# A change to a kernel

A Trainium2 kernel in Tile. Each change is traced through the code before it is run; then its result is given, and at the end why.

## The inputs

From the reference program:

~~~python
D_MODEL = 1024
BATCH = 1
SEQ = 1024
DEPTH = 1
DEC_BATCH = 1
DEC_SEQ = 1024
PAST_LEN = 128
N_META = 16
GRID_W = 64
HEAD_DIM = 64
N_Q_HEADS = 8
N_KV_HEADS = 2
ATTN_WIDTH = N_Q_HEADS * HEAD_DIM
KV_WIDTH = N_KV_HEADS * HEAD_DIM
LRU_WIDTH = D_MODEL - ATTN_WIDTH
LRU_BLOCKS = 8
LRU_BLOCK_W = LRU_WIDTH // LRU_BLOCKS
IN_WIDTH = ATTN_WIDTH + 2 * KV_WIDTH + 2 * LRU_WIDTH
CONV_W = 4
CONV_LEFT = 2
LRU_C = 8.0
ROPE_AXIS_DIM = HEAD_DIM // 2
ROPE_THETA = 10000.0
Q_BLOCK = 128
FFN_HIDDEN = -(-8 * D_MODEL // (3 * 256)) * 256
EPS = 1e-6
kernel_name = "hymba_griffin_axial_gqa_encoder"
_drawn_inputs = setup_inputs
def setup_inputs(seed: int = 0) -> dict:
    key = jax.random.key(seed)
    ks = jax.random.split(key, 24)
    f32 = jnp.float32
    nrm = lambda k, shape, scale: scale * jax.random.normal(k, shape, f32)
    gain = lambda k, shape: 1.0 + 0.02 * jax.random.normal(k, shape, f32)
    u = jax.random.uniform(ks[14], (DEPTH, 2, LRU_WIDTH), f32, minval=0.9, maxval=0.999)
    s = u ** (1.0 / LRU_C)
    lru_lam = jnp.log(s) - jnp.log1p(-s)
    return {
        "x_prompt": jax.random.normal(ks[0], (BATCH, SEQ, D_MODEL), f32),
        "x_sample": jax.random.normal(ks[1], (DEC_BATCH, DEC_SEQ, D_MODEL), f32),
        "meta_tokens": nrm(ks[2], (N_META, D_MODEL), 1.0),
        "norm_mix_g": gain(ks[3], (DEPTH, D_MODEL)),
        "w_in": nrm(ks[4], (DEPTH, D_MODEL, IN_WIDTH), D_MODEL ** -0.5),
        "q_norm_g": gain(ks[5], (DEPTH, HEAD_DIM)),
        "k_norm_g": gain(ks[6], (DEPTH, HEAD_DIM)),
        "conv_w": nrm(ks[7], (DEPTH, CONV_W, LRU_WIDTH), CONV_W ** -0.5),
        "conv_b": nrm(ks[8], (DEPTH, LRU_WIDTH), 0.01),
        "lru_w_a": nrm(ks[9], (DEPTH, 2, LRU_BLOCKS, LRU_BLOCK_W, LRU_BLOCK_W), LRU_BLOCK_W ** -0.5),
        "lru_b_a": nrm(ks[10], (DEPTH, 2, LRU_WIDTH), 0.01),
        "lru_w_x": nrm(ks[11], (DEPTH, 2, LRU_BLOCKS, LRU_BLOCK_W, LRU_BLOCK_W), LRU_BLOCK_W ** -0.5),
        "lru_b_x": nrm(ks[12], (DEPTH, 2, LRU_WIDTH), 0.01),
        "lru_lam": lru_lam,
        "attn_out_g": gain(ks[15], (DEPTH, ATTN_WIDTH)),
        "lru_out_g": gain(ks[16], (DEPTH, LRU_WIDTH)),
        "w_out": nrm(ks[17], (DEPTH, D_MODEL, D_MODEL), D_MODEL ** -0.5),
        "norm_ffn_g": gain(ks[18], (DEPTH, D_MODEL)),
        "w_gate_up": nrm(ks[19], (DEPTH, D_MODEL, 2 * FFN_HIDDEN), D_MODEL ** -0.5),
        "w_down": nrm(ks[20], (DEPTH, FFN_HIDDEN, D_MODEL), FFN_HIDDEN ** -0.5),
        "final_norm_g": gain(ks[21], (D_MODEL,)),
    }
def setup_inputs(seed=0):
    import zlib
    import numpy as np
    out = dict(_drawn_inputs(seed))
    spreads = {}
    factors = {'q_norm_g': 4.66,
     'k_norm_g': 4.675,
     'lru_b_a': 21.95,
     'lru_b_x': 8.0,
     'attn_out_g': 14.993,
     'lru_out_g': 15.025,
     'norm_ffn_g': 5.18,
     'final_norm_g': 7.489}
    for name, (base, spread) in spreads.items():
        noise = np.random.default_rng([zlib.crc32(name.encode()), seed]).standard_normal(out[name].shape)
        drawn = base * np.exp(spread * noise) if base else spread * noise
        out[name] = __import__('jax').numpy.asarray(drawn.astype(out[name].dtype))
    for name, factor in factors.items():
        out[name] = (out[name] * factor).astype(out[name].dtype)
    return out
~~~

## The kernel

This version passes the check below. Parts that the changes do not touch are left out, as marked.

~~~python
from contextlib import ExitStack
import concourse.bass as bass
import concourse.tile as tile
from concourse import mybir
from concourse._compat import with_exitstack
from concourse.masks import make_identity
F32 = mybir.dt.float32
F32R = mybir.dt.float32r
AF = mybir.ActivationFunctionType
ALU = mybir.AluOpType
AX = mybir.AxisListType
PSUM = bass.MemoryType.PSUM
P = 128
D = 1024
KD = D // P
NT = 1024
TT = NT // P
NM = 16
L = NT + NM
HD = 64
NH = 8
NKV = 2
LW = 512
CT = LW // P
HID = 2816
NHT = HID // P
EPS = 1e-6
LRU_C = 8.0
K_AT = 3
TK = 0.0
ROPE_GAP = 12.0
GELU_A = 0.044715
GELU_S = 0.7978845608028654
NEG = -3.0e38
def cols(ap):
    n = 1
    for d in ap.shape[1:]:
        n *= d
    return n
class Engine:
    COST = {
# ... lines 42 to 46 left out
    SYNC = 0.1
    def __init__(self, eng, kind, plan):
        self.eng, self.kind, self.plan, self.free, self.sqrt = eng, kind, plan, 0.0, False
    def __getattr__(self, op):
        fn = getattr(self.eng, op)
        def emit(*args, **kw):
            plan = self.plan
            aps = [a for a in (*args, *kw.values()) if hasattr(a, "dep_tracking_offset")]
            aps = [a[:] if not hasattr(a, "ap") else a for a in aps]
            out = kw["out"] if "out" in kw else args[0]
            out = out[:] if not hasattr(out, "ap") else out
            outs = [out] + ([kw["accum_out"]] if "accum_out" in kw else [])
            ins = [a for a in aps if not any(a is o for o in aps[:1])]
            start = plan.ready(ins, outs)
            if op == "dma_start":
# ... lines 62 to 66 left out
                return fn(*args, **kw)
            if self.kind == "pe" and plan.depth == 0:
                plan.pace(max(start, self.free))
                start = plan.ready(ins, outs)
            n = cols(out)
            cost = self.COST[self.kind](op, max(map(cols, ins)) if op == "tensor_reduce" else n, args)
            if self.kind == "act":
                cost += 0.05 * hasattr(kw.get("bias"), "ap") + 0.14 * hasattr(kw.get("scale"), "ap")
                sq = AF.Sqrt in args
                if sq != self.sqrt and (sq or op == "activation"):
                    cost += 1.28
                    self.sqrt = sq
# ... lines 79 to 88 left out
class Plan:
    LEAD = 0.3
    def __init__(self):
        self.now = self.end = self.dma = 0.0
        self.depth = 0
        self.tasks = []
        self.tiles = {}
        self.slots = {}
    @staticmethod
    def key(ap):
        dims = list(ap.ap)
        lo = ap.offset % dims[0][0] if dims[0][0] else ap.offset
        hi = lo + 1
        for st, n in dims[1:]:
            if st > 0:
                hi += st * (n - 1)
            else:
                lo += st * (n - 1)
        p0 = ap.offset // dims[0][0] if dims[0][0] else 0
        return ap.tensor, (lo, hi, p0, p0 + dims[0][1])
    def ready(self, ins, outs):
        t = 0.0
        for aps, k in ((ins, 0), (outs, 1)):
            for ap in aps:
                tile, (lo, hi, p0, p1) = self.key(ap)
                if not hasattr(tile, "cap_key"):
                    continue
                d = self.tiles.get(tile.name)
# ... lines 117 to 120 left out
                for (l, h, q0, q1), v in d.items():
                    if l < hi and lo < h and q0 < p1 and p0 < q1:
                        t = max(t, v[0], v[1] if k else 0.0)
        return t
    def done(self, ins, outs, end):
        self.end = max(self.end, end)
        for aps, k in ((ins, 1), (outs, 0)):
            for ap in aps:
                tile, iv = self.key(ap)
                if not hasattr(tile, "cap_key"):
                    continue
                v = self.tiles.setdefault(tile.name, {}).setdefault(iv, [0.0, 0.0])
                v[k] = max(v[k], end)
                self.slots[tile.cap_key] = max(self.slots.get(tile.cap_key, 0.0), end)
    def pace(self, start):
        while True:
            t = min((e[0] for e in self.tasks), default=1e9)
            if t > start:
                break
            self.now = max(self.now, t)
            self.tick()
    def spawn(self, g, wait=0.0):
        self.tasks.append([self.now + wait, g])
        return g
    def tick(self, us=0.0):
        self.now += us
        for e in list(self.tasks):
            if e[0] <= self.now + 1e-6:
                end, self.end = self.end, 0.0
                self.depth += 1
                try:
                    wait = next(e[1])
                    e[0] = max(self.now + 0.05, self.end - self.LEAD) if wait is None else self.now + wait
                except StopIteration:
                    self.tasks.remove(e)
                self.depth -= 1
                self.end = max(self.end, end)
    def live(self, *gs):
        return any(e[1] is g for e in self.tasks for g in gs)
    def wait_for(self, cond):
        while not cond():
            self.now = max(self.now, min(e[0] for e in self.tasks))
            self.tick()
    def finish(self, *gs):
        self.wait_for(lambda: not self.live(*gs))
    def drain(self):
        while self.tasks:
            self.finish(*[e[1] for e in self.tasks])
@with_exitstack
def hymba_kernel(ctx, tc, ins, outs, dbg=None):
    nc = tc.nc
    plan = Plan()
    pe, act, dve, pool = (Engine(e, k, plan) for e, k in (
        (nc.tensor, "pe"), (nc.scalar, "act"), (nc.vector, "dve"), (nc.gpsimd, "pool")))
    sync = Engine(nc.sync, "sync", plan)
    spawn, tick, live, wait_for, finish, drain = (
        plan.spawn, plan.tick, plan.live, plan.wait_for, plan.finish, plan.drain)
    sb = ctx.enter_context(tc.tile_pool(name="sb", bufs=1))
    ctx.enter_context(tc.manual_schedule())
    def slot(tag, shape, dt=F32, name=None):
        return sb.tile(shape, dt, tag=tag, name=name or tag)
    def fv(ap):
        return ap.bitcast(F32)
    def dump(name, ap):
        if dbg is not None and name in dbg:
            sync.dma_start(out=dbg[name], in_=ap)
    idf = sb.tile([P, P], F32, name="idf")
    make_identity(nc, idf)
    ones2 = sb.tile([P, 2], F32, name="ones2")
    dve.memset(ones2, 1.0)
    onec = ones2[:, 0:1]
    negh = sb.tile([P, TT], F32, name="negh")
    dve.memset(negh, -0.5)
    sm = ctx.enter_context(tc.tile_pool(name="sm", bufs=4))
    ropeC = {n: sb.tile([P, TT, HD], F32, name="ropeC" + n) for n in "qk"}
    ropeS = {n: sb.tile([P, TT, HD], F32, name="ropeS" + n) for n in "qk"}
    gk_b = sb.tile([P, HD], F32, name="gk_b")
    meta_lru = sb.tile([P, CT, NM], F32, name="meta_lru")
    convw = sb.tile([P, CT, 4], F32, name="convw")
    convb = sb.tile([P, CT], F32, name="convb")
    hb_a = sb.tile([P, 2, CT], F32, name="hb_a")
    hb_x = sb.tile([P, 2, CT], F32, name="hb_x")
    c2 = sb.tile([P, 2, CT], F32, name="c2")
    c2n = sb.tile([P, 2, CT], F32, name="c2n")
    c2d = sb.tile([P, 2, CT], F32, name="c2d")
    g_att = sb.tile([P, CT], F32, name="g_att")
    g_lru = sb.tile([P, CT], F32, name="g_lru")
    kmeta = sb.tile([NM, P], F32, name="kmeta")
    vmeta = sb.tile([NM, NKV, P], F32R, name="vmeta")
    def bcast_rows(ap, n=P):
        return ap[None, :].to_broadcast([n, ap.shape[0]])
    def setup_rope(arena):
        arena2 = slot(S_Z[2], [P, 1024], name="setup2")
        gq_b = arena[:, 0:HD]
        sync.dma_start(out=gq_b, in_=bcast_rows(ins["q_norm_g"][0]))
        sync.dma_start(out=gk_b, in_=bcast_rows(ins["k_norm_g"][0]))
        rc = arena2[:, 0:512].rearrange("p (t d) -> p t d", d=HD)
        rs = arena2[:, 512:1024].rearrange("p (t d) -> p t d", d=HD)
        sync.dma_start(out=rc, in_=ins["rope"][0].rearrange("(t p) d -> p t d", p=P))
        sync.dma_start(out=rs, in_=ins["rope"][1].rearrange("(t p) d -> p t d", p=P))
        yield 8.0
        for nm, g, scale in (("k", gk_b, 1.0), ("q", gq_b, 0.125)):
            gs = arena[:, 128:192] if nm == "q" else arena[:, 192:256]
            pool.tensor_scalar(gs, g, scale, None, ALU.mult)
            pool.tensor_tensor(ropeC[nm], rc, gs[:, None, :].to_broadcast([P, TT, HD]), ALU.mult)
            yield
            gv = gs.rearrange("p (a b c) -> p a b c", a=2, b=2)
            for a in range(2):
                for b in range(2):
                    c0 = a * 32 + b * 16
                    pool.tensor_tensor(
                        ropeS[nm][:, :, c0:c0 + 16],
                        rs[:, :, c0:c0 + 16],
                        gv[:, a, 1 - b, :][:, None, :].to_broadcast([P, TT, 16]),
                        ALU.mult,
                    )
                yield
    def setup_lru(arena):
        with nc.allow_non_contiguous_dma(reason="small per-channel parameters"):
            for j in range(4):
                sync.dma_start(out=convw[:, :, j], in_=ins["conv_w"][0, j].rearrange("(c p) -> p c", p=P))
            sync.dma_start(out=convb, in_=ins["conv_b"][0].rearrange("(c p) -> p c", p=P))
            sync.dma_start(out=g_att, in_=ins["attn_out_g"][0].rearrange("(c p) -> p c", p=P))
            sync.dma_start(out=g_lru, in_=ins["lru_out_g"][0].rearrange("(c p) -> p c", p=P))
            lam = arena[:, 256:264].rearrange("p (d c) -> p d c", d=2)
            for dst, nm in ((hb_a, "lru_b_a"), (hb_x, "lru_b_x"), (lam, "lru_lam")):
                for d in range(2):
                    sync.dma_start(out=dst[:, d, :], in_=ins[nm][0, d].rearrange("(c p) -> p c", p=P))
        yield 50.0
        dve.tensor_scalar(hb_a, hb_a, 0.5, None, ALU.mult)
        dve.tensor_scalar(hb_x, hb_x, 0.5, None, ALU.mult)
        w = lambda i: arena[:, 264 + 8 * i:272 + 8 * i].rearrange("p (d c) -> p d c", d=2)
        ab, e, t, t2, acc, mx = (w(i) for i in range(6))
        dve.scalar_tensor_tensor(ab, lam, -1.0, lam, ALU.mult, ALU.max)
        act.activation(e, ab, AF.Exp, scale=-1.0)
        dve.tensor_scalar(t, e, 2.0, None, ALU.add)
        dve.reciprocal(t, t)
        dve.tensor_tensor(t, t, e, ALU.mult)
        dve.tensor_tensor(t2, t, t, ALU.mult)
        dve.memset(acc, 1.0 / 19.0)
        for k in range(8, -1, -1):
            dve.tensor_tensor(acc, acc, t2, ALU.mult)
            dve.tensor_scalar(acc, acc, 1.0 / (2 * k + 1), None, ALU.add)
            yield 0.6
        dve.tensor_tensor(acc, acc, t, ALU.mult)
        dve.tensor_scalar(mx, lam, -1.0, 0.0, ALU.mult, ALU.max)
        dve.scalar_tensor_tensor(acc, acc, 2.0, mx, ALU.mult, ALU.add)
        dve.tensor_scalar(c2, acc, -0.5 * LRU_C, None, ALU.mult)
        dve.tensor_scalar(c2n, acc, 0.5 * LRU_C, None, ALU.mult)
        dve.tensor_scalar(c2d, acc, -1.0 * LRU_C, None, ALU.mult)
    def rstd(src_ss, n, width, cols=1):
        ms = sm.tile([P, cols], F32, tag=f"ms{cols}", name="ms")
        pool.tensor_scalar(ms[:n], src_ss, 1.0 / width, EPS, ALU.mult, ALU.add)
        r = sm.tile([P, cols], F32, tag=f"rs{cols}", name="rs")
        pool.tensor_tensor(r[:n], ms[:n], negh[:n, :cols], ALU.pow)
        return r
    class WStream:
        def __init__(self, items, lo_eng, hi_dve=False):
            self.hi_dve = hi_dve
            self.items = items
            self.n_load = 0
            self.n_split = 0
            self.raw = {}
            self.out = {}
            self.lo_eng = lo_eng
        def load(self):
            i = self.n_load
            if i >= len(self.items):
                return
            self.n_load += 1
            raw = slot(f"wr{i % 2}", [P, 4, 256], name="wraw")
            for dst, src in self.items[i]:
                sync.dma_start(out=raw[:, :, dst], in_=src)
            self.raw[i] = raw
        def split(self):
# ... lines 296 to 301 left out
            lo = slot(f"wl{i % 2}", [P, 4, 256], F32R, name="wlo")
            if self.hi_dve and 2 <= i < 10:
                dve.tensor_copy(hi, raw)
            else:
# ... lines 306 to 308 left out
        def prime(self, n_split=1):
            self.load()
            self.load()
            for _ in range(n_split):
                self.split()
        def take(self, i, ahead=True):
            if ahead:
                while self.n_split < min(i + 2, len(self.items)):
                    self.split()
                    self.load()
            return self.out.pop(i)
    def wcols(w, kh, c0, n):
        return w[kh * 512:(kh + 1) * 512, c0:c0 + n].rearrange("(k p) c -> p k c", p=P)
    def mm3(out, lh, ll, rh, rl, first, last):
        pe.matmul(out, lhsT=lh, rhs=rh, start=first, stop=False)
        pe.matmul(out, lhsT=lh, rhs=rl, start=False, stop=False)
        pe.matmul(out, lhsT=ll, rhs=rh, start=False, stop=last)
    def chain(*gs):
        for g in gs:
            yield from g
    S_Q = [f"s{i}" for i in range(4)]
    S_Z = [f"s{i}" for i in range(4, 8)]
    S_K, S_C, S_CH, S_CL, S_XIN, S_GW, S_GR = (f"s{i}" for i in range(10, 17))
# ... lines 332 to 334 left out
    def norm_task(src, dst, g_b, n):
        ss = sm.tile([P, 1], F32, tag="ss", name="ss")
        act.activation(dst[:n], src[:n], AF.Square, accum_out=ss[:n])
        yield
        r = rstd(ss[:n], n, D)
        yield
        dve.scalar_tensor_tensor(dst[:n], src[:n], r[:n], g_b[:n], ALU.mult, ALU.mult)
    def trans_half(mk, xn, xs, c0, n, hf):
        tp = mk([P, 4, P], "tp")
        for i in range(4):
            k = hf * 4 + i
            pe.transpose(tp[:, i, :n], xn[:n, k * P:(k + 1) * P], idf[:n, :n])
        hi, lo = xs[hf][:, :, c0:c0 + n], xs[2 + hf][:, :, c0:c0 + n]
        act.copy(hi, tp[:, :, :n])
        dve.tensor_tensor(lo, tp[:, :, :n], fv(hi), ALU.subtract)
    class Trunk:
        pass
    def p1_begin(T, b):
        T.x = ins["x"][b]
# ... lines 354 to 363 left out
        T.ws = WStream(items, lambda i: pool if 2 <= i else dve, True)
        T.xs = [slot(t, [P, 4, L], F32R, name="xs" + t) for t in X4]
        T.g = sm.tile([P, D], F32, tag="rope", name="gmix", bufs=1)
        T.xt = {}
        T.xn = {}
        T.xt_tags = [S_CH, S_CL] + (S_Q[0:2] if b == 0 else [])
        T.xn_tags = [S_XIN, S_GW] + (S_Q[2:4] if b == 0 else [])
        T.nbuf = len(T.xt_tags)
    def xload(T, t):
        T.xt[t] = slot(T.xt_tags[t % T.nbuf], [P, D], name="xt")
        sync.dma_start(out=T.xt[t], in_=T.x[t * P:(t + 1) * P, :])
    def xnorm(T, t):
        T.xn[t] = slot(T.xn_tags[t % T.nbuf], [P, D], name="xn")
        yield from norm_task(T.xt.pop(t), T.xn[t], T.g, P)
        if t + T.nbuf < TT:
            xload(T, t + T.nbuf)
    def xprep(T, mk, gap):
        nx = spawn(xnorm(T, 0))
        for t in range(TT):
            while live(nx):
                yield
            if t + 1 < TT:
                nx = spawn(xnorm(T, t + 1))
            for hf in range(2):
                trans_half(mk, T.xn[t], T.xs, NM + t * P, P, hf)
                yield gap
            T.ready = t + 1
    def p1(T, b):
        T.st = ExitStack()
        ps = T.ps = T.st.enter_context(tc.tile_pool(name="ps", bufs=1, space=PSUM))
        st = ExitStack()
        ps_a = st.enter_context(tc.tile_pool(name="ps_a", bufs=1, space=PSUM))
        T.tset, T.ti = (0, 1, 2), 0
        def bank(tag, shape, name):
            return (ps_a if tag[0] == "a" else ps).tile(shape, F32, tag=tag, name=name)
        def bank_t(shape, name):
            T.ti += 1
            return bank(f"t{T.tset[T.ti % len(T.tset)]}", shape, name)
        T.bank, T.bank_t = bank, bank_t
        ws, xs = T.ws, T.xs
        def xk(k):
            return xs[k // 4][:, k % 4], xs[2 + k // 4][:, k % 4]
        ktok = slot(S_K, [P, TT, P], name="ktok")
        vst = slot("V", [P, TT, NKV, P], F32R, name="vst")
        qtok = []
        def norm_rope(ps, dst, C, S, nt, H, tmp, prev, done):
            n = nt * H * HD
            while live(*prev):
                yield
            tmp = tmp()
            xnn, sq = tmp[:, 0:n], tmp[:, 512:512 + n]
            act.activation(sq.rearrange("p (t d) -> p t d", t=nt), ps, AF.Square)
            yield
            ss = sm.tile([P, nt * H], F32, tag=f"ssh{nt * H}", name="ssh")
            dve.tensor_reduce(ss.rearrange("p (t h) -> p t h", t=nt), sq.rearrange("p (t h d) -> p t h d", t=nt, d=HD),
                              AX.X, ALU.add)
            yield
            r = rstd(ss, P, HD, nt * H)
            yield
            for t in range(nt):
                dve.tensor_tensor(
                    xnn[:, t * H * HD:(t + 1) * H * HD].rearrange("p (h d) -> p h d", d=HD),
                    ps[:, t, :].rearrange("p (h d) -> p h d", d=HD),
                    r[:, t * H:(t + 1) * H][:, :, None].to_broadcast([P, H, HD]), ALU.mult)
            done.append(1)
            while b == 0 and live(rp):
                yield
            def swapped(eng, bb):
                for t in range(nt):
                    sl = slice(t * H * HD, (t + 1) * H * HD)
                    xv = xnn[:, sl].rearrange("p (h a b c) -> p h a b c", a=2, b=2, c=16)
                    sv = sq[:, sl].rearrange("p (h a b c) -> p h a b c", a=2, b=2, c=16)
                    Sv = S[:, t].rearrange("p (a b c) -> p a b c", a=2, b=2)
                    eng.tensor_tensor(
                        sv[:, :, :, bb, :], xv[:, :, :, 1 - bb, :],
                        Sv[:, :, bb, :][:, None].to_broadcast([P, H, 2, 16]), ALU.mult)
            swapped(dve, 1)
            yield
            pool.tensor_tensor(
                dst.rearrange("p t (h d) -> p t h d", d=HD), xnn.rearrange("p (t h d) -> p t h d", t=nt, d=HD),
                C[:, :, None, :].to_broadcast([P, nt, H, HD]), ALU.mult)
            swapped(pool, 0)
            yield
            dve.tensor_tensor(dst, dst, sq.rearrange("p (t d) -> p t d", t=nt), ALU.add)
            done.append(2)
        r_tasks, r_done, live_c = [], {}, {}
        def rope_tmp(tag):
            return lambda: slot(tag, [P, D], name="ropet")
        def q_post(ps, t, qc):
            act.copy(qtok[t // 2][:, :, qc * 256:qc * 256 + 256], ps)
            r_done[(qc, t)] = [1]
            yield
        def q_rope(qc, t, tmp):
            dst = qtok[t // 2][:, :, qc * 256:qc * 256 + 256]
            yield from norm_rope(dst, dst, ropeC["q"][:, t:t + 2, :], ropeS["q"][:, t:t + 2, :], 2, 4,
                                 tmp, [], r_done[(qc, t)])
        def q_ropes():
            while (0, 0) not in r_done:
                yield
            yield from q_rope(0, 0, rope_tmp(S_GR))
            while live(*lru_tasks):
                yield
            for qc, t in ((1, 0), (0, 2), (1, 2), (0, 4), (1, 4), (0, 6), (1, 6)):
                while (qc, t) not in r_done:
                    yield
                yield from q_rope(qc, t, lambda: sm.tile([P, D], F32, tag="rope", name="ropet", bufs=1))
                yield ROPE_GAP
        def kv_post(ps, t, nt, tmp, prev):
            vs = ps[:, :, 128:256].rearrange("p t (v d) -> p t v d", v=NKV)
            act.copy(vst[:, t:t + nt, :, 0:HD], vs)
            yield
            dve.tensor_tensor(vst[:, t:t + nt, :, HD:P], vs, fv(vst[:, t:t + nt, :, 0:HD]), ALU.subtract)
            yield from norm_rope(ps[:, :, 0:128], ktok[:, t:t + nt, :], ropeC["k"][:, t:t + nt, :],
                                 ropeS["k"][:, t:t + nt, :], nt, NKV, tmp, prev,
                                 r_done.setdefault(t, []))
        def kv_meta_post(kp):
            vs = kp[:, 128:256].rearrange("p (v d) -> p v d", v=NKV)
            act.copy(vmeta[:, :, 0:HD], vs)
            yield
            dve.tensor_tensor(vmeta[:, :, HD:P], vs, fv(vmeta[:, :, 0:HD]), ALU.subtract)
            tmp = slot(S_Z[2], [P, 512], name="ropem")[:NM, 0:256]
            act.copy(tmp[:, 128:256], kp[:, 0:128])
            act.activation(tmp[:, 0:128], tmp[:, 128:256], AF.Square)
            yield
            ss = sm.tile([P, NKV], F32, tag="ssh2", name="ssh")
            dve.tensor_reduce(ss[:NM], tmp[:, 0:128].rearrange("p (h d) -> p h d", d=HD), AX.X, ALU.add)
            yield
            r = rstd(ss[:NM], NM, HD, NKV)
            yield
            for v in range(NKV):
                dve.scalar_tensor_tensor(
                    kmeta[:, v * HD:(v + 1) * HD], tmp[:, 128 + v * HD:128 + (v + 1) * HD],
                    r[:NM, v:v + 1], gk_b[:NM], ALU.mult, ALU.mult)
        def conv_done(ct):
            wait_for(lambda: ct in live_c)
            finish(live_c[ct])
        def tok_half(ps, c0, n, wh, wl, hf, first, last):
            for k in range(4):
                xh, xl = xk(hf * 4 + k)
                mm3(ps, xh[:, c0:c0 + n], xl[:, c0:c0 + n], wh[:, k, :], wl[:, k, :],
                    first and k == 0, last and k == 3)
        def q_mm(qc, wbase, order, ready):
            banks = []
            for kh in range(2):
                wh, wl = ws.take(wbase + kh)
                for t in range(TT):
                    i = t // 2
                    if kh == 0 and t % 2 == 0:
                        ready(order[i])
                        banks.append(bank(order[i], [P, 2, 256], "qp"))
                    tok_half(banks[i][:, t % 2, :], NM + t * P, P, wh, wl, kh,
                             kh == 0 and t % 2 == 0, kh == 1 and t % 2 == 1)
                    if t % 2 == 1 and kh == 1:
                        if not qtok:
                            wait_for(lambda: CT - 1 in live_g)
                            qtok.extend(slot(S_Q[i], [P, 2, 512], name=f"qtok{i}") for i in range(4))
                        spawn(q_post(banks[i], t - 1, qc))
                    tick()
                    yield kh, t
        w0, w1 = ws.take(0, False), ws.take(1, False)
        def xm_task():
            xm = slot(S_C, [P, D], name="xm")
            xmn = slot("H", [P, D], name="xmn")
            sync.dma_start(out=xm[:NM], in_=ins["meta_tokens"])
            yield 6.0
            yield from norm_task(xm, xmn, T.g, NM)
            yield
            for hf in range(2):
                trans_half(bank_t, xmn, xs, 0, NM, hf)
        if b == 0:
            nx = T.nx
            xm = spawn(xm_task(), 40.0)
            setup = slot(S_Z[3], [P, 1024], name="setup")
            rp, lr = spawn(setup_rope(setup)), spawn(setup_lru(setup), 20.0)
        for t in range(TT + 1):
            if b == 0 and t + 2 < TT:
                nx.append(spawn(xnorm(T, t + 2)))
            if b == 0 and t < TT:
                finish(nx[t])
            if t > 2:
                wait_for(lambda: r_done.get(t - 3))
            if t:
                kp = bank(f"d{t % 2}", [P, 1, 256], "qp0")
            for hf in range(2):
                if b == 0 and t < TT:
                    trans_half(bank_t, T.xn[t], xs, NM + t * P, P, hf)
                tick()
                if t:
                    tok_half(kp[:, 0], NM + (t - 1) * P, P, *(w0, w1)[hf], hf, hf == 0, hf == 1)
                tick()
            if t:
                r_tasks.append(spawn(kv_post(kp, t - 1, 1, rope_tmp(S_Z[t % 2]), r_tasks[-2:-1])))
        if b == 0:
            finish(xm)
            mp = bank("a0", [NM, 256], "mp")
            for kh in range(2):
                tok_half(mp, 0, NM, *(w0, w1)[kh], kh, kh == 0, kh == 1)
            r_tasks.append(spawn(kv_meta_post(mp)))
        r0_tasks = list(r_tasks)
        arena = T.arena = slot("H", [P, 8192], name="arena")
        z = {}
        NB_ = L + NT
        la, lv, lw = (arena[:, i * NB_:(i + 1) * NB_] for i in range(3))
        ltr = [arena[:, 3 * NB_ + 512 * i:3 * NB_ + 512 * (i + 1)] for i in range(3)]
        more = slot("s2", [P, 2, 512], name="ltr")
        ltr += [more[:, 0], more[:, 1]]
        gwr = slot(S_GR, [P, 4, P], name="gwr")
        pool.memset(gwr, 0.0)
        xins = [slot(t, [P, L + 4], name="xin") for t in ("s0", S_XIN)]
        for xin in xins:
            pool.memset(xin[:, 0:2], 0.0)
            pool.memset(xin[:, L + 2:L + 3], 0.0)
        css = [slot(t, [P, L], name="c") for t in ("s1", S_C)]
        ch = slot(S_CH, [P, L], F32R, name="ch")
        cl = slot(S_CL, [P, L], F32R, name="cl")
        gwt = slot(S_GW, [P, 2, 4, P], F32R, name="gwt")
        cnt = [0]
        def gw_load(ct):
            for e in range(2):
                for i, nm in enumerate(("lru_w_a", "lru_w_x")):
                    sync.dma_start(
                        out=gwr[e * 64:(e + 1) * 64, 2 * i:2 * i + 2, e * 64:(e + 1) * 64],
                        in_=ins[nm][0, :, 2 * ct + e].rearrange("d i j -> i d j"))
        def gate_task(ct, d, c0, c1):
            n = c1 - c0
            o = c0 if d == 0 else NT + c0
            if n == NM:
                tr = arena[:, 8192 - NM:]
            else:
                tr = ltr[cnt[0] % (5 if ct < CT - 1 else 3)]
                cnt[0] += 1
            a, v, w_ = la[:, o:o + n], lv[:, o:o + n], lw[:, o:o + n]
            for i, (dst, hb) in enumerate(((tr, hb_a), (v, hb_x))):
                gp = bank_t([P, 512], "gp")
                m = 2 * i + d
                mm3(gp[:, :n], gwt[:, 0, m, :], gwt[:, 1, m, :], ch[:, c0:c1], cl[:, c0:c1], True, True)
                act.activation(dst, gp[:, :n], AF.Tanh, scale=0.5, bias=hb[:, d, ct:ct + 1])
            yield
            act.activation(a, tr, AF.Exp, scale=c2[:, d, ct:ct + 1], bias=c2[:, d, ct:ct + 1])
# ... lines 603 to 608 left out
        def conv_task(ct):
            xin, cs = xins[ct % 2], css[ct % 2]
            dve.tensor_scalar(cs, xin[:, 0:L], convw[:, ct, 0:1], convb[:, ct:ct + 1], ALU.mult, ALU.add)
            dve.scalar_tensor_tensor(cs, xin[:, 1:1 + L], convw[:, ct, 1:2], cs, ALU.mult, ALU.add)
            yield
            dve.scalar_tensor_tensor(cs, xin[:, 2:2 + L], convw[:, ct, 2:3], cs, ALU.mult, ALU.add)
            dve.scalar_tensor_tensor(cs, xin[:, 3:3 + L], convw[:, ct, 3:4], cs, ALU.mult, ALU.add)
            yield
        sf, sr = slice(0, L), slice(L, NB_)
        live_f, live_r, live_g, live_z = {}, {}, {}, {}
        def lru_task(ct):
            live_c[ct] = spawn(conv_task(ct))
            while live(live_c[ct]) or (ct and (ct - 1 not in live_g or live(*live_g[ct - 1]))):
                yield
            cs = css[ct % 2]
# ... lines 624 to 632 left out
            for i, (d, c0, c1) in enumerate([(0, 0, NM), (0, NM, NM + 512), (0, NM + 512, L),
                                             (1, NM + 512, L), (1, NM, NM + 512)]):
                if ct and i == 0:
                    while ct - 1 not in live_f or live(live_f[ct - 1]):
                        yield
                if ct and i == 3:
                    while ct - 1 not in live_r or live(live_r[ct - 1]):
                        yield
                while ct == CT - 1 and i > 3 and live(live_g[ct][i - 3]):
                    yield
                live_g[ct].append(spawn(gate_task(ct, d, c0, c1)))
                if i:
                    yield
            while live(*live_g[ct]):
                yield
            yield
# ... lines 649 to 651 left out
            rec = sm.tile([P, NT], F32, tag="rope", name="rec", bufs=1)
            mul = pool if ct < CT - 1 else dve
            def fwd():
                mul.tensor_tensor(lv[:, sf], lv[:, sf], lw[:, sf], ALU.mult)
                yield
                dve.tensor_tensor_scan(lv[:, 0:NM], la[:, 0:NM], lv[:, 0:NM], 0.0, ALU.mult, ALU.add)
                yield
                dve.tensor_tensor_scan(rec, la[:, NM:L], lv[:, NM:L], lv[:, NM - 1:NM], ALU.mult, ALU.add)
            def rev():
                yield
                mul.tensor_tensor(lv[:, sr], lv[:, sr], lw[:, sr], ALU.mult)
                yield
                dve.tensor_tensor_scan(lv[:, sr][:, ::-1], la[:, sr][:, ::-1], lv[:, sr][:, ::-1], 0.0,
                                       ALU.mult, ALU.add)
                yield
                (pool if ct < CT - 1 else dve).tensor_tensor(rec, rec, lv[:, sr], ALU.add)
            live_f[ct] = spawn(fwd())
            live_r[ct] = spawn(rev())
            yield
            while live(live_f[ct], live_r[ct], *live_z[ct]):
                yield
            yield
            dve.scalar_tensor_tensor(z[ct], z[ct], 0.25, rec, ALU.mult, ALU.mult)
        def gelu_task(ct, o, r0):
            t = z[ct][:, r0:r0 + 512]
            act.activation(t, o, AF.Square, scale=GELU_A ** 0.5)
            yield
            dve.scalar_tensor_tensor(t, t, 1.0, o, ALU.add, ALU.mult)
            yield
            act.activation(t, t, AF.Tanh, scale=GELU_S)
            yield
            dve.scalar_tensor_tensor(t, t, 1.0, o, ALU.add, ALU.mult)
        lin_chunks = [(0, 348), (348, 694), (694, L)] if b == 0 else [(NM, NM + 512), (NM + 512, L)]
        def lru_mm(ct, wbase):
# ... lines 686 to 689 left out
            for kh in range(2):
                wh, wl = ws.take(wbase + kh)
                for ai, (o, w0, c0, c1) in enumerate(accs):
# ... lines 693 to 699 left out
                    if kh == 1:
# ... lines 701 to 703 left out
                        if w0 == 0:
# ... lines 705 to 710 left out
                            if c1 == L:
                                lru_tasks.append(spawn(lru_task(ct)))
                        else:
                            if ct not in z:
                                finish(*r0_tasks)
                                z[ct] = slot(S_Z[ct], [P, NT], name=f"z{ct}")
                            live_z.setdefault(ct, []).append(spawn(gelu_task(ct, o, c0 - NM)))
                    tick()
        def z_task():
            while live(T.k_task):
                yield
            zw = T.zw = [slot(t, [P, CT, NT], F32R, name="zw") for t in ("XH0", "XL0")]
            zs = T.zs = slot("wl0", [P, NT], name="zs")
            zq = slot("wh0", [P, NT], name="zq")
            for ct in range(CT):
                while live(lru_tasks[ct]):
                    yield
                act.mul(zw[0][:, ct], z[ct], g_lru[:, ct:ct + 1])
# ... lines 729 to 736 left out
        def h_task():
            while live(T.k_task, *lru_tasks):
                yield
            T.h = slot("H", [P, TT, D], name="h")
            for t in range(TT):
                sync.dma_start(out=T.h[:, t, :], in_=T.x[t * P:(t + 1) * P, :])
        def k_prep():
            while CT - 1 not in live_g or live(*live_g[CT - 1]):
                yield
            T.kh = kh_ = [slot(t, [P, L], F32R, name="kh") for t in (S_C, S_CH)]
# ... lines 747 to 773 left out
        T.n_z = 0
        T.ropes = spawn(q_ropes())
        def ready(o):
            if o[0] == "t":
                wait_for(lambda: CT - 1 in live_g and not live(*live_g[CT - 1]))
            if o[0] == "d":
                finish(*live_z[CT - 1][int(o[1]):int(o[1]) + 1])
        for _ in q_mm(0, 10, ("a0", "a1", "d0", "a2"), ready):
            pass
        T.q1 = q_mm(1, 12, ("d1", "t0", "t1", "d0"), ready)
        for kh, t in T.q1:
            if t == 0:
                T.k_task = spawn(k_prep())
                spawn(h_task())
            if t == TT - 1:
                break
        T.z_task = spawn(z_task())
        finish(T.k_task)
        st.close()
        T.r_done = r_done
        T.vst, T.qtok = vst, qtok
    def attention(T, b):
        vst, qtok, kh_, kl_ = T.vst, T.qtok, T.kh, T.kl
        bank, bank_t = T.bank, T.bank_t
        T.tset = (0, 1)
        S = T.st.enter_context(tc.tile_pool(name="ps_s", bufs=1, space=PSUM)).tile([P, 3, 512], F32, name="S")
        dve.memset(S[:, 2, 346:348], NEG)
        def out_block(aw, wt, t, c0, n, r, tmp=None):
            op = bank("d1", [P, 512], "op")[:, :n]
            cs_ = slice(c0, c0 + n)
            for ct in range(CT):
                a_h, a_l = aw(ct)
                w_h, w_l = wt(ct)
                mm3(op, a_h, a_l, w_h, w_l, ct == 0, ct == CT - 1)
                if ct < CT - 1 and (n == 512 or ct == 1):
                    yield
            if tmp is None:
                dve.scalar_tensor_tensor(T.h[:, t, cs_], op, r, T.h[:, t, cs_], ALU.mult, ALU.add)
            else:
                act.mul(tmp[:, c0 // 512], op, r)
                pool.tensor_tensor(T.h[:, t, cs_], tmp[:, c0 // 512], T.h[:, t, cs_], ALU.add)
            yield True
        wl_t = {}
        def wl_raw(ck):
            raw = slot(f"wr{ck % 2}", [P, CT, 256], name="wlraw")
            sync.dma_start(out=raw, in_=w_out[LW:, ck * 256:(ck + 1) * 256].rearrange("(k p) c -> p k c", p=P))
            return raw
        def wl_split(ck, raw):
            hi = slot(("wh1", "s7")[ck % 2], [P, CT, 256], F32R, name="wLh")
            lo = slot(("wl1", "wl0")[ck % 2], [P, CT, 256], F32R, name="wLl")
            act.copy(hi, raw)
            for ct in range(CT):
                yield
                pool.tensor_tensor(lo[:, ct], raw[:, ct], fv(hi[:, ct]), ALU.subtract)
            wl_t[ck] = (hi, lo)
        def out_l():
            raws = [wl_raw(0), wl_raw(1)]
            while live(T.z_task):
                yield
            sp = bank("t2", [P, TT, 2], "sp")
            for t in range(TT):
                pe.matmul(sp[:, t, :], lhsT=T.zs[:, t * P:(t + 1) * P], rhs=ones2, start=True, stop=True)
            ssl = sm.tile([P, TT], F32, tag="ssl", name="ssl")
            dve.tensor_copy(ssl, sp[:, :, 0])
            rl = rstd(ssl, P, LW, TT)
            def splits(cks):
                for ck in cks:
                    yield from wl_split(ck, raws.pop(0))
                    if ck < 2:
                        raws.append(wl_raw(ck + 2))
            spawn(splits((0, 1)))
            for ck in range(4):
                while ck not in wl_t:
                    yield
                yield
# ... lines 849 to 853 left out
                if ck < 2:
                    spawn(splits((ck + 2,)))
                if ck == 2:
                    T.wa_task = spawn(wa_task())
            T.l_done = True
        pt_b = []
# ... lines 860 to 862 left out
        wa = []
        T.l_done = False
        def wa_raw(ct):
            raw = slot(f"wr{ct % 2}", [P, D], name="woraw")
            sync.dma_start(out=raw, in_=w_out[ct * P:(ct + 1) * P, :])
            return raw
        def wa_task():
            raws = [wa_raw(0), wa_raw(1)]
            while not T.l_done:
                yield
            wa.extend(slot(t, [P, CT, D], F32R, name="wA") for t in ("XH0", "XL0"))
            for ct in range(CT):
                act.copy(wa[0][:, ct], raws[ct])
                (dve, pool)[ct % 2].tensor_tensor(wa[1][:, ct], raws[ct], fv(wa[0][:, ct]), ALU.subtract)
                if ct + 2 < CT:
                    raws.append(wa_raw(ct + 2))
                yield 2.0
        NSUB = 4 * NH * 2
        later = []
        def qs_prep(qb, pr):
            wait_for(lambda: len(T.r_done.get((pr // 2, qb * 2), "")) > 2)
            tp = bank("t2", [P, 256], "qtp")
            for s in range(2):
                pe.transpose(tp[:, s * P:(s + 1) * P], qtok[qb][:, s, pr * P:(pr + 1) * P], idf)
            e, o = qs_t[:, pr % 2, 0, :], qs_t[:, pr % 2, 1, :]
            act.copy(e[0:64], tp[0:64])
            act.copy(o[64:128], tp[64:128])
            later.append(lambda: dve.tensor_tensor(e[64:128], tp[0:64], fv(e[0:64]), ALU.subtract))
            later.append(lambda: dve.tensor_tensor(o[0:64], tp[64:128], fv(o[64:128]), ALU.subtract))
        KC = [(0, 348), (347, 348), (694, 346)]
        p_t = {}
        nm_t = {}
        def scores(j):
            hh, s = (j // 2) % NH, j % 2
            v = hh // 4
            q = qs_t[:, (hh // 2) % 2, hh % 2, s * P:(s + 1) * P]
            for c, (k0, n) in enumerate(KC):
                pe.matmul(S[:, c, :n], lhsT=q, rhs=kh_[v][:, k0:k0 + n], start=True, stop=False)
                pe.matmul(S[:, c, :n], lhsT=q, rhs=kl_[v][:, k0:k0 + n], start=False, stop=True)
        def rowmax(j):
            m3 = sm.tile([P, 4], F32, tag="m3", name="m3")
            for c in range(3):
                dve.tensor_reduce(m3[:, c:c + 1], S[:, c, :347], AX.X, ALU.max)
            dve.tensor_reduce(m3[:, 3:4], m3[:, 0:3], AX.X, ALU.max, negate=True)
            nm_t[j] = m3
        def expo(j):
            wait_for(lambda: T.n_z >= min(j, 3))
            nm = nm_t.pop(j)[:, 3:4]
            pt = slot(p_tags[j % 4], [P, 3 * 347], name="pexp")
            ssum = sm.tile([P, 1], F32, tag="ssum", name="ssum")
            act.activation(pt.rearrange("p (a b) -> p a b", a=3), S[:, :, :347], AF.Exp, bias=nm, accum_out=ssum)
            p_t[j] = (pt, ssum)
        def normalise(j):
            pt, ssum = p_t[j]
            r = sm.tile([P, 1], F32, tag="rsum", name="rsum")
            dve.reciprocal(r, ssum)
            pool.tensor_tensor(pt[:, :L], pt[:, :L], r.to_broadcast([P, L]), ALU.mult)
        def p_trans(j, part):
            u = (j // 2) % 2
            pt = p_t[j][0]
            cols = slice((j % 2) * P, (j % 2 + 1) * P)
            tp = bank_t([P, 4, P], "ptp")
            for i in range(4):
                k = part * 4 + i
                pe.transpose(tp[:, i, :], pt[:, k * P:(k + 1) * P], idf)
            ks = slice(part * 4, part * 4 + 4)
            hi, lo = pt_b[u][:, 0, ks, cols], pt_b[u][:, 1, ks, cols]
            act.copy(hi, tp)
            later.append(lambda: dve.tensor_tensor(lo, tp, fv(hi), ALU.subtract))
        def p_trans_meta(hd):
            u = hd % 2
            tp = bank("t2", [NM, 256], "ptmp")
            for s in range(2):
                pe.transpose(tp[:, s * P:(s + 1) * P], p_t.pop(2 * hd + s)[0][:, NT:L], idf)
            act.copy(pt_m[:, u, 0, :], tp)
            later.append(lambda: dve.tensor_tensor(pt_m[:, u, 1, :], tp, fv(pt_m[:, u, 0, :]), ALU.subtract))
        at_t = {}
        def pv(hd):
# ... lines 941 to 946 left out
            for k in range(TT):
                for s in range(2):
                    pe.matmul(o, lhsT=vst[:, k, v, :], rhs=pt_b[u][:, s, k, :], start=(k == 0 and s == 0), stop=False)
                if k == 3:
                    yield
            for s in range(2):
                pe.matmul(o, lhsT=vmeta[:, v, :], rhs=pt_m[:, u, s, :], start=False, stop=(s == 1))
            keep = slice((hh % 2) * HD, (hh % 2 + 1) * HD)
            other = slice((1 - hh % 2) * HD, (2 - hh % 2) * HD)
# ... lines 956 to 960 left out
        def out_a(qb):
# ... lines 962 to 978 left out
            ssa = sm.tile([P, 2], F32, tag="ssa", name="ssa")
# ... lines 980 to 988 left out
        T.n_pv = T.a_begun = T.a_done = T.n_x2 = T.n_sub = 0
        def fill():
            yield from out_l()
            while len(wa) == 0 or live(T.wa_task):
                yield
            for qb in range(4):
                while T.n_pv < (qb + 1) * NH:
                    yield
                yield from out_a(qb)
        x2 = T.x2 = []
        X2S = ["s2", "s0", "s1", "s3", S_C, S_GW, S_XIN, S_GR]
        X2_FREE = [lambda: T.a_done > 0, lambda: T.a_begun > 1, lambda: T.a_done > 1 and T.a_begun > 2,
                   lambda: T.a_done > 1 and T.n_sub > 60] + [lambda: T.a_done > 2 and T.n_sub >= NSUB] * 2 + \
                  [lambda: T.a_done > 3] * 2
        def x2norm():
            while T.a_done < 1 or live(T.ropes):
                yield
            g2 = sm.tile([P, D], F32, tag="rope", name="gffn", bufs=1)
            sync.dma_start(out=g2, in_=bcast_rows(ins["norm_ffn_g"][0]))
            yield 4.0
            for t in range(TT):
                while not X2_FREE[t]():
                    yield
                x2.append(slot(X2S[t], [P, D], name="x2n"))
                yield from norm_task(T.h[:, t, :], x2[t], g2, P)
                T.n_x2 = t + 1
                yield
        spawn(x2norm())
        filler = fill()
        pvs = iter(())
        qs_prep(0, 0)
        def flush():
            for f in later:
                f()
            later.clear()
        flush()
        for j in range(-1, NSUB + 2):
# ... lines 1026 to 1040 left out
            tick(TK)
            if j >= 3 and j % 2 == 1:
                pvs = pv((j - 3) // 2)
            next(pvs, None)
            if j < 1:
                for _ in range(4):
                    next(T.q1)
            elif not next(filler, None):
                next(filler, None)
            if 0 <= j - 1 < NSUB:
                p_trans(j - 1, 1)
                if j % 2 == 0:
                    p_trans_meta((j - 1) // 2)
            if (j + 3) % 4 == 0 and 4 <= j + 3 < NSUB:
                qs_prep((j + 3) // 16, ((j + 3) // 4) % 4)
            T.n_sub = j + 2
            tick(TK)
        for _ in pvs:
            pass
        while T.a_begun < 4:
            next(filler)
        for _ in range(2):
# ... lines 1063 to 1066 left out
        for _ in filler:
            tick()
            while len(early) < min(T.n_x2, 4):
                t = len(early)
                trans_half(bank_t, x2[t], [xs[0], None, xs[1]], t * P, P, 0)
                early.append(t)
        T.n_early = len(early)
        dump(f"h1{b}", T.h)
        T.st.close()
    def ffn(T, b, nxt):
# ... lines 1077 to 1079 left out
        ps_g = st.enter_context(tc.tile_pool(name="ps_g", bufs=5, space=PSUM))
        ps_d = st.enter_context(tc.tile_pool(name="ps_d3", bufs=3, space=PSUM))
        ws = T.ws2
        xs = [T.x2s[0], slot("XH0", [P, 4, NT], F32R, name="x2XH0"), T.x2s[1], slot("XL0", [P, 4, NT], F32R, name="x2XL0")]
        def x2t(hf, ts):
            for t in ts:
                wait_for(lambda: T.n_x2 > t)
                trans_half(lambda sh, nm: ps_d.tile(sh, F32, tag="d", name=nm), T.x2[t], xs, t * P, P, hf)
                yield
# ... lines 1089 to 1103 left out
        def gu(t, side=iter(())):
            accs = [ps_g.tile([P, 512], F32, tag="g", name="gu") for _ in range(4)]
            ah = slot(f"s{2 * (t % 3)}", [P, NT], F32R, name="acth")
            al = slot(f"s{2 * (t % 3) + 1}", [P, NT], F32R, name="actl")
            for kh in range(2):
                wh, wl = ws.take(2 * t + kh)
                for i in range(4):
                    w0 = (i % 2) * P
                    c0 = (i // 2) * 512
                    for k in range(4):
# ... lines 1114 to 1116 left out
                        if k % 2:
                            next(side, None)
                    if kh == 1 and i % 2 == 1:
                        g, u = accs[i - 1], accs[i]
                        sg = slot(S_XIN if i == 1 else S_GW, [P, 2, 512], name="silu")
# ... lines 1122 to 1127 left out
        def down(ts, tmps=None):
            for t in range(TT):
                for hf in range(2):
                    op = ps_d.tile([P, 512], F32, tag="d", name="dn")
# ... lines 1132 to 1139 left out
                    else:
                        tmp = tmps[:, t % 2]
                        act.copy(tmp, op)
                        pool.tensor_tensor(h[:, t, cs_], tmp, h[:, t, cs_], ALU.add)
                    yield t, hf
        def final(t):
            ss = sm.tile([P, 2], F32, tag="ssf", name="ssf")
            for hf in range(2):
                jk = ps_g.tile([P, 512], F32, tag="g", name="jk")
                act.activation(jk, h[:, t, hf * 512:hf * 512 + 512], AF.Square, accum_out=ss[:, hf:hf + 1])
            pool.tensor_tensor(ss[:, 0:1], ss[:, 0:1], ss[:, 1:2], ALU.add)
            r = rstd(ss[:, 0:1], P, D)
            yield 2.5
            dve.scalar_tensor_tensor(h[:, t, :], h[:, t, :], r, gf_b, ALU.mult, ALU.mult)
            sync.dma_start(out=out[t * P:(t + 1) * P, :], in_=h[:, t, :])
# ... lines 1155 to 1168 left out
        for i, g in enumerate(groups):
            while nxt_gu <= min(NHT - 1, g[-1] + 1):
                wd_load(nxt_gu)
                gu(nxt_gu)
# ... lines 1173 to 1177 left out
        if nxt is not None:
# ... lines 1179 to 1185 left out
            spawn(xprep(nxt, lambda sh, nm: ps_g.tile(sh, F32, tag="g", name=nm), 0.8))
        for t, hf in down(groups[-1]):
            tick()
            if hf == 1:
                spawn(final(t))
        drain()
        st.close()
# ... lines 1193 to 1201 left out
        T.ws2 = WStream(items, lambda i: pool if i % 2 else dve)
# ... lines 1203 to 1206 left out
    for T in trunks:
        T.ffn_begin = lambda T=T: ffn_stream(T)
    T = trunks[0]
# ... lines 1210 to 1217 left out
    T.nx = []
    for t in range(2):
        T.nx.append(spawn(xnorm(T, t)))
        finish(T.nx[t])
        T.ws.split()
# ... lines 1223 to 1227 left out
_INS = ['meta_tokens', 'norm_mix_g', 'w_in', 'q_norm_g', 'k_norm_g', 'conv_w', 'conv_b',
        'lru_w_a', 'lru_b_a', 'lru_w_x', 'lru_b_x', 'lru_lam', 'attn_out_g', 'lru_out_g', 'w_out',
        'norm_ffn_g', 'w_gate_up', 'w_down', 'final_norm_g']
def rope_tables():
    import numpy as np
    freqs = 10000.0 ** (-np.arange(0, 32, 2, dtype=np.float64) / 32.0)
    t = np.arange(NT)
    row = (t // 64)[:, None] * freqs
    col = (t % 64)[:, None] * freqs
    c = np.concatenate([np.cos(row), np.cos(row), np.cos(col), np.cos(col)], axis=1)
    s = np.concatenate([-np.sin(row), np.sin(row), -np.sin(col), np.sin(col)], axis=1)
    return np.stack([c, s]).astype(np.float32)
def build(inputs, dbg_shapes=None):
    import numpy as np
    import concourse.bacc as bacc
    nc = bacc.Bacc("TRN2", target_bir_lowering=False, num_devices=1)
    arrays, ins = {}, {}
    def put(name, a):
        a = np.ascontiguousarray(a)
        arrays[name] = a
        return nc.dram_tensor(name, a.shape, mybir.dt.from_np(a.dtype), kind="ExternalInput").ap()
    xs = [put("in_x_prompt", inputs["x_prompt"]), put("in_x_sample", inputs["x_sample"])]
    ins["x"] = [a[0] for a in xs]
    for n in _INS:
        ins[n] = put("in_" + n, inputs[n])
    ins["rope"] = put("in_rope", rope_tables())
    outs = [nc.dram_tensor(f"out_{i}", (1, NT, D), F32, kind="ExternalOutput").ap()[0] for i in range(2)]
    dbg = {n: nc.dram_tensor(n, s, F32, kind="ExternalOutput").ap() for n, s in (dbg_shapes or {}).items()}
    with tile.TileContext(nc) as tc:
        hymba_kernel(tc, ins, outs, dbg)
    return nc, arrays
def kernel(**inputs):
    from concourse.bass_utils import run_bass_kernel_spmd
    nc, arrays = build(inputs)
    r = run_bass_kernel_spmd(nc, [arrays], core_ids=[0])
    return tuple(r.results[0][f"out_{i}"] for i in range(2))
~~~

## The check

Each version is built for the chip and then run in the instruction-level simulator with its race detector on. The run must end, and the outputs must be finite and agree with the reference within bounds. A version can fail by a data race, a semaphore race, a deadlock, NaN or inf, wrong values, a read of memory that it has not written, or a refusal by the build. The simulator fills memory that was never written with NaN and refuses most reads of bytes that still belong to an earlier tile. Tile gives a tile its slot at its first write; tiles of one tag take their slots in the order in which the code first writes them, while other ready work may be reordered; a deadlock over slots is found when the kernel is built.

## Change 1, to the kernel above

~~~diff
--- before.py
+++ after.py
@@ -209,7 +209,8 @@
     vmeta = sb.tile([NM, NKV, P], F32R, name="vmeta")
     def bcast_rows(ap, n=P):
         return ap[None, :].to_broadcast([n, ap.shape[0]])
-    def setup_rope(arena):
+    def setup_rope(T_, arena):
+        T_.rope_k = False
         arena2 = slot(S_Z[2], [P, 1024], name="setup2")
         gq_b = arena[:, 0:HD]
         sync.dma_start(out=gq_b, in_=bcast_rows(ins["q_norm_g"][0]))
@@ -220,6 +221,9 @@
         sync.dma_start(out=rs, in_=ins["rope"][1].rearrange("(t p) d -> p t d", p=P))
         yield 8.0
         for nm, g, scale in (("k", gk_b, 1.0), ("q", gq_b, 0.125)):
+            T_.rope_k = nm == "q"
+            if nm == "q":
+                yield 30.0
             gs = arena[:, 128:192] if nm == "q" else arena[:, 192:256]
             pool.tensor_scalar(gs, g, scale, None, ALU.mult)
             pool.tensor_tensor(ropeC[nm], rc, gs[:, None, :].to_broadcast([P, TT, HD]), ALU.mult)
@@ -426,7 +430,7 @@
                     ps[:, t, :].rearrange("p (h d) -> p h d", d=HD),
                     r[:, t * H:(t + 1) * H][:, :, None].to_broadcast([P, H, HD]), ALU.mult)
             done.append(1)
-            while b == 0 and live(rp):
+            while b == 0 and not T.rope_k:
                 yield
             def swapped(eng, bb):
                 for t in range(nt):
@@ -532,9 +536,9 @@
                 trans_half(bank_t, xmn, xs, 0, NM, hf)
         if b == 0:
             nx = T.nx
-            xm = spawn(xm_task(), 40.0)
+            xm = spawn(xm_task(), 28.0)
             setup = slot(S_Z[3], [P, 1024], name="setup")
-            rp, lr = spawn(setup_rope(setup)), spawn(setup_lru(setup), 20.0)
+            rp, lr = spawn(setup_rope(T, setup)), spawn(setup_lru(setup), 20.0)
         for t in range(TT + 1):
             if b == 0 and t + 2 < TT:
                 nx.append(spawn(xnorm(T, t + 2)))
~~~

### Trace

1. The diff, in order.
 - `setup_rope(T_, arena)` sets `T_.rope_k = False` in its first step. It still writes `setup2` (tag s6) and `gq_b`.
 - At each loop head `T_.rope_k = nm == "q"`. For "q" there is a `yield 30.0` before the Pool operations that read `rc`, `rs` and `gq_b`.
 - `norm_rope` waits on `T.rope_k` instead of `live(rp)`.
 - `xm_task` is delayed 28.0 instead of 40.0 (tags s11 and H, and columns 0:16 of `xs`).
 - The spawn passes `T`. No shape, bank or semaphore is named.

2. Is the flag set before it is read? `rp` is spawned before the `for t` loop. The first `kv_post` is spawned at t = 1, and `norm_rope` reads the flag only after several yields. By then `tick()` has run the first step of `rp`, which holds `T_.rope_k = False`. For b = 1, `b == 0 and ...` short-circuits, so the missing attribute on the second trunk is never read. This closes.

3. Are the K tables written when the flag turns True? In the "k" trip the code emits `ropeC["k"]`, yields, emits two `ropeS` pieces, yields, emits two more and yields. Only then does the loop head set True. All five table writes therefore precede any K reader in emission, and Tile's dependency tracking makes the cross-engine waits. `gk_b` is loaded in the first step, also before `kv_meta_post`.

4. Could Q read `ropeC["q"]` or `ropeS["q"]` unwritten, since True now comes about 30 µs before they are written? The first Q reader is `q_rope(0, 0, ...)`. It waits for `r_done[(0, 0)]`, set in `q_post` after `q_mm` has reached kh = 1. That follows the nine-trip loop, the meta product and ten weight items of LRU work. `rp` needs about 8 + 3 + 30 + 3 µs from its spawn, far earlier. This closes by a wide margin.

5. Who else uses the slots that `rp` now holds longer? `setup` sits in s7 and `setup2` in s6. `rope_tmp(S_Z[t % 2])` uses s4 and s5 only. `z[2]` and `z[3]` take s6 and s7 after `finish(*r0_tasks)`, which no longer implies that `rp` ended. However, `ct` = 2 comes after two earlier LRU channel groups, well past 44 µs. `setup_lru` uses columns 256 on of `setup`, apart from 0:64 and 128:256.

6. The remaining s6 user in `p1` is `slot(S_Z[2], [P, 512], name="ropem")` in `kv_meta_post`. If its first write, `act.copy(tmp[:, 128:256], ...)`, were emitted before the last Q read of `rs`, the slot could not be released for it, and the Pool `rstd` behind it would precede those Q reads: a cycle. Before the change K tasks waited on `live(rp)`; now only planned time separates the two.

7. Times from the spawn. Q's Pool work begins near 8 + 3 + 30 = 41, and its last `rs` read is emitted near 43 to 44. `ropem` needs the loop ended, `finish(xm)`, 24 meta matmuls and one more step. The xm bound is 28 + 6 + about 4 = 38, plus about 2.6 for matmuls and a step: about 42. That bound alone does not close the question.

8. The loop is the other bound. Per middle trip there are 8 fp32 transposes and 24 products of 256 columns. The Trainium skill gives about N / 2.4 ns per warm matmul, so the products cost about 2.6 µs, and the transposes, evacuations and waits on `finish(nx[t])` come on top. Nine trips give roughly 38 to 48 µs; the COST table is left out, so this is not exact. With 2.6 for `mp` and the first `kv_meta_post` step, `ropem` lands near 42 to 51, mostly after 44.

9. Does the earlier `xm_task` collide? `xmn` in H is read by its transposes before `finish(xm)`, and `arena` takes H afterwards. `xm` in s11 precedes `css`. Its `bank_t` tiles rotate with emission, and columns 0:16 of `xs` are disjoint from `NM + t * P`. Each closes.

10. The flag, tables and Q readers are ordered. The riskiest access is `ropem` in s6 against the delayed reads of `rs`. The lines that hold it are the `for t in range(TT + 1)` loop with `finish(xm)`, whose estimated length mostly exceeds Q's end, by a modest margin. The forecast is a pass; a slot deadlock at the build is the alternative.

Verdict before the run: it passes the check (chance of passing: 62 in 100).

### Result

The version deadlocked.

~~~text
DeadlockException: Deadlock detected!
Tile pin_727 (needed by I-753, InstMatmult from kernel.py::87) is waiting for a slot of tag 'a0' of pool 'ps_a' (bufs=1); all of that tag's slots are held by mp_667.
Tile ropem_748 (needed by I-749, InstTensorCopy from kernel.py::87) is waiting for a slot of tag 's6' of pool 'sb' (bufs=1); all of that tag's slots are held by setup2_157.
Tile wraw_828 (needed by I-829, InstDMACopy from kernel.py::67) is waiting for a slot of tag 'wr0' of pool 'sb' (bufs=1); all of that tag's slots are held by wraw_736.
If the tiles on a line above must be live at the same time, raise bufs= for their tag or give some of them another tag.
  line 1265, in kernel: nc, arrays = build(inputs)
  line 1260, in build: with tile.TileContext(nc) as tc:
~~~

## Trying a fix

Step 6 found it: `ropem_748` waits for `s6`, held by `setup2_157`, whose Q reads come too late. Its copy also reads `mp_667`, so `pin_727` waits for `a0`; `wraw_828` behind `wraw_736` likely follows. `yield 30.0` set this off; emission must finish `rp` before `ropem`.

~~~diff
--- before.py
+++ after.py
@@ -559,5 +559,5 @@
                 r_tasks.append(spawn(kv_post(kp, t - 1, 1, rope_tmp(S_Z[t % 2]), r_tasks[-2:-1])))
         if b == 0:
-            finish(xm)
+            finish(xm, rp)
             mp = bank("a0", [NM, 256], "mp")
             for kh in range(2):
~~~

`finish(xm, rp)` makes every Q-table read of `setup2` and `setup` precede `mp` and `ropem` in emission, whatever the planned times; it also covers `z[2]` and `z[3]`. `rp` waits on no other task, so the call ends. K ropes still start at the early flag, and no slot or bank is added. The remaining risk is a second fault from `xm_task` at 28.0 or from a shifted interleaving in left-out lines, which looks small. Chance of passing: 88 in 100.

The patched version passed the check.

The run confirms that the patched version builds and passes the simulator's check; it was not run on a chip. The patch cures the fault and keeps the early K flag. It gives up emitting the meta product while `rp` is unfinished. Putting `ropem` on the `sm` tag "rope" should remove this cycle too, since every read of `T.g` is emitted by then; it was not run, and no printed wait would then put the end of `rp` before `z[2]` and `z[3]`. The try calls the `wraw` line likely a consequence; how that slot is held rests on the left-out lines of `split`.

## Why change 1 failed

The deciding rule comes from the check's stated facts and the message: a slot of one buffer passes on only after all accesses to its holder, and tiles of one tag take it in the code's order of first writes. Before the change trip 5 of the loop could not pass until `rp` had ended: it waited for tile 2, which waited for tile 0, which waited on `live(rp)`.

On a chip. The build stops while the instructions are being ordered, so no program exists and nothing reaches a chip.

The trace in hindsight. Step 6 found the pair that the message names. That the cycle closes through the Pool `rstd` is its reading of the code, since the message lists only the waits for slots. Step 8 dismissed it with "Nine trips give roughly 38 to 48 µs", a range that was not derived. Its own figures give eight product trips of about 2.6 µs, 21 µs, plus 64 transposes, a few µs more. The evacuations and waits that it put on top were never counted. Without them step 7's bound is the one left: `ropem` near 42, against a last `rs` read near 43 to 44, which pointed to failure. Step 10 then named that loop as what holds `ropem` back, but emission order rested on planned times with no wait behind them. Step 4 also miscounts: items 0 and 1 are the K and V weights and `q_mm` starts at item 10, so at most eight weight items are LRU work, not ten; its conclusion stands.

Step 6 did not say how the K tasks' wait had held `ropem` back: `kv_meta_post` never calls `norm_rope`, so the gate was indirect, through `r_done.get(t - 3)` and `prev`. The change removed that gate and also cut the delay; step 7 put the 28.0 into its bound without noting that the old 40.0 would have put that bound 12 µs later, past the last `rs` read. The runs showed no second fault.

To carry over. When a task's wait is weakened and some of its reads are delayed, list every later tile on the tags of the buffers it still reads. Where those reads could stand behind work that needs the later tile, require a wait that puts them before its first write, or give it another slot, and treat an estimated time margin as an open risk.
